# A change to a kernel

A Trainium2 kernel in Tile. Each change is traced through the code before it is run; then its result is given, and at the end why.

## The inputs

From the reference program:

~~~python
D_MODEL = 1024
BATCH = 1
SEQ = 512
DEPTH = 1
HG_HEADS = 8
HG_DK = 128
HG_DV = D_MODEL // HG_HEADS
HG_CHUNK = 32
NSA_HEADS = 8
NSA_GROUPS = 2
NSA_REP = NSA_HEADS // NSA_GROUPS
NSA_DK = 128
NSA_DV = 128
CMP_BLOCK = 32
CMP_STRIDE = 16
CMP_HIDDEN = 128
SLC_BLOCK = 64
SLC_TOPK = 16
WINDOW = 512
Q_BLOCK = 64
FORCE_SCORE = 1e4
REL_BUCKETS = 32
REL_MAX_DIST = 128
N_GROUPS = 4
EXP_PER_GROUP = 8
N_EXPERTS = N_GROUPS * EXP_PER_GROUP
TOPK_IN_GROUP = 2
D_EXPERT = D_MODEL // 2
MOE_BLOCK = 128
ALPHA = (2 * DEPTH) ** 0.25
BETA = (8 * DEPTH) ** -0.25
SPLITS = (HG_HEADS * HG_DK, HG_HEADS * HG_DK, HG_HEADS * HG_DV, HG_HEADS * HG_DV,
          NSA_HEADS * NSA_DK,
          NSA_GROUPS * NSA_DK, NSA_GROUPS * NSA_DV,
          NSA_GROUPS * NSA_DK, NSA_GROUPS * NSA_DV,
          NSA_GROUPS * NSA_DK, NSA_GROUPS * NSA_DV,
          3 * NSA_HEADS, D_MODEL, D_MODEL)
D_IN = sum(SPLITS)
CHUNK = 64
N_MIXERS = 4
N_HEADS = 16
HEAD_DIM = D_MODEL // N_HEADS
def setup_inputs(seed=0):
    out = dict(first_inputs(seed))
    for name, value in second_inputs(seed + 1).items():
        if name != "x":
            out[name + "_2"] = value
    return out
def setup_inputs(seed=0):
    import zlib
    import numpy as np
    out = dict(_drawn_inputs(seed))
    spreads = {}
    factors = {'b_in': 5.6,
     'hg_lb_logits': 4.167,
     'hg_norm_w': 4.765,
     'cmp_pos_k': 8.0,
     'cmp_w1_k': 3.786,
     'cmp_b1_k': 64.0,
     'cmp_w2_k': 4.246,
     'cmp_pos_v': 6.76,
     'cmp_b1_v': 34.875,
     'rel_bias': 3.037,
     'router_grp_b': 22.815,
     'router_exp_b': 16.789}
    for name, (base, spread) in spreads.items():
        noise = np.random.default_rng([zlib.crc32(name.encode()), seed]).standard_normal(out[name].shape)
        drawn = base * np.exp(spread * noise) if base else spread * noise
        out[name] = __import__('jax').numpy.asarray(drawn.astype(out[name].dtype))
    for name, factor in factors.items():
        out[name] = (out[name] * factor).astype(out[name].dtype)
    return out
~~~

## The kernel

This version passes the check below. Parts that the changes do not touch are left out, as marked.

~~~python
import math
from contextlib import ExitStack
import numpy as np
import concourse.bass as bass
import concourse.tile as tile
from concourse import mybir
from concourse.masks import make_identity
F32 = mybir.dt.float32
F32R = mybir.dt.float32r
BF = mybir.dt.bfloat16
I32 = mybir.dt.int32
U8 = mybir.dt.uint8
# ... lines 13 to 16 left out
DRAM = bass.MemoryType.DRAM
NEG = -1e30
def AP(t, off, ap):
    return bass.AP(tensor=t.tensor, offset=t.offset + off, ap=ap)
class G:
    pass
def consts(g, pool, wpool):
    nc = g.nc
    g.ident = pool.tile([128, 128], F32, name="ident")
# ... lines 26 to 32 left out
    g.ws = WS(g, wpool, 3, 4)
class Parts:
    def __init__(self, tiles, h):
        self.tiles, self.h = tiles, h
    def __getitem__(self, ix):
        return self.tiles[ix[1] // self.h][(ix[0], ix[1] % self.h) + ix[2:]]
class WS:
    def __init__(self, g, pool, nraw, nhi):
        self.g, self.pool, self.nraw, self.nhi = g, pool, nraw, nhi
    def raw(self, a, b):
        return self.pool.tile([128, a, b], F32, tag="raw", name="raw", bufs=self.nraw)
    def load(self, a, b, src, queue=None):
        raw = self.raw(a, b)
        (queue or self.g.nc.sync).dma_start(raw, src)
        return raw
    def half(self, rv, a, b):
        nc = self.g.nc
        hi = self.pool.tile([128, a, b], F32R, tag="whi", name="whi", bufs=self.nhi)
        lo = self.pool.tile([128, a, b], F32R, tag="wlo", name="wlo", bufs=self.nhi)
        self.last_hi = nc.scalar.activation(hi, rv, AF.Copy)
        self.last = nc.vector.tensor_tensor(lo, rv, hi.bitcast(F32), op=ALU.subtract)
        return hi, lo
# ... lines 55 to 60 left out
def mm3(nc, ps, terms):
    n = len(terms)
    for i, (lh, ll, rh, rl) in enumerate(terms):
        nc.tensor.matmul(ps, lh, rh, start=(i == 0), stop=False)
        nc.tensor.matmul(ps, lh, rl, start=False, stop=False)
        last = nc.tensor.matmul(ps, ll, rh, start=False, stop=(i == n - 1))
# ... lines 67 to 70 left out
        for ps, t in zip(pss, terms):
# ... lines 72 to 78 left out
def rms_diag(g, pool, x, i, keep=None, jtag=("junk", 2)):
# ... lines 80 to 82 left out
    nc.scalar.activation(junk, x, AF.Square, accum_out=ss)
    g.last_sqrt = nc.scalar.activation(ss, ss, AF.Sqrt, bias=g.eps6, scale=1.0 / 1024)
    nc.vector.reciprocal(ss, ss)
    dg = (keep or pool).tile([128, 128], F32, name="dg", tag="dg", bufs=4)
    nc.vector.tensor_scalar(dg, g.ident, ss, None, op0=ALU.mult)
# ... lines 88 to 91 left out
        ps = [pp.tile([128, 4, 128], F32, name="tps", tag=t, bufs=b) for t, b in ptags]
# ... lines 93 to 103 left out
NOV = 16
SWAP, EARLY = 8, 3
def layer_norm_stats(g, pool, x, tag):
    nc = g.nc
    st = pool.tile([128, 2, 6], F32, name=tag + "st", tag=tag + "st", bufs=2)
    nc.vector.bn_stats(st[:, 0], x[:, 0:512])
    nc.vector.bn_stats(st[:, 1], x[:, 512:1024])
    mv = pool.tile([128, 3], F32, name=tag + "mv", tag=tag + "mv", bufs=4)
# ... lines 112 to 116 left out
def layer_norm(g, pool, x, total, gain, bias, out, tag, accum=None):
    nc = g.nc
    mv = pool.tile([128, 2], F32, name=tag + "mv", tag=tag + "mv", bufs=4)
    if total.shape[1] == 2:
        nc.vector.tensor_scalar(mv[:, 0:1], total[:, 0:1], total[:, 1:2], -1.0 / 1024, op0=ALU.add, op1=ALU.mult)
    else:
        nc.vector.tensor_scalar(mv[:, 0:1], total, -1.0 / 1024, None, op0=ALU.mult)
    junk = pool.tile([128, 1024], F32, name="ljunk", tag="ljunk", bufs=1)
    nc.scalar.activation(junk, x, AF.Square, bias=mv[:, 0:1], accum_out=mv[:, 1:2])
    g.last_sqrt = nc.scalar.activation(mv[:, 1:2], mv[:, 1:2], AF.Sqrt, bias=g.eps5, scale=1.0 / 1024)
    nc.vector.scalar_tensor_tensor(out, x, mv[:, 0:1], gain, op0=ALU.add, op1=ALU.mult)
    nc.vector.reciprocal(mv[:, 1:2], mv[:, 1:2])
    nc.vector.scalar_tensor_tensor(out, out, mv[:, 1:2], bias, op0=ALU.mult, op1=ALU.add,
                                   **({} if accum is None else {"accum_out": accum}))
    return mv
# ... lines 132 to 135 left out
def route_state(g, pool):
    nc = g.nc
    r = g.route = G()
    r.row = pool.tile([128, 2, 4], F32, name="row")
    r.rowi = pool.tile([128, 2, 4], I32, name="rowi")
    r.c = pool.tile([128, 2, 4], F32, name="comb")
    r.eb = pool.tile([128, NOV], F32, name="eb")
    r.nov = pool.tile([128, 1], I32, name="nov")
    r.at = pool.tile([128, 32], I32, name="at")
    r.obase = pool.tile([128, 1], F32, name="obase")
    r.iot = iota(g, pool, [128, 128], [[1, 128]], "iot")
    r.pidx = iota(g, pool, [128, 1], [[0, 1]], "pidx", 1)
    r.II = pool.tile([128, 64], F32, name="II")
    nc.vector.tensor_tensor(r.II, g.ident[:, 0:64], g.ident[:, 64:128], op=ALU.add)
class Front:
    def __init__(self, g, pool, work, pp, ptags, x1d, sc2, sh2, mods, w_rg, w_re, b_rg, b_re):
        nc = g.nc
        self.g, self.pool, self.work, self.pp, self.ptags, self.x1d = g, pool, work, pp, ptags, x1d
# ... lines 154 to 190 left out
    def tile(self, i, x, total, h2):
        g, pool, pp = self.g, self.work, self.pp
        nc = g.nc
        nc.gpsimd.dma_start(self.x1d[128 * i:128 * i + 128], x)
        t = pool.tile([128, 8, 128], F32, name="h2T", tag="h2T", bufs=1)
        for q in range(2):
            ps = pp.tile([128, 4, 128], F32, name="rt", tag=self.ptags[2], bufs=self.ptags[3])
            for k in range(4):
                nc.tensor.transpose(ps[:, k], x[:, 4 * q + k:1024:8], g.ident)
            nc.scalar.copy(t[:, 4 * q:4 * q + 4], ps)
        for k in range(8):
            nc.tensor.matmul(self.lps[:, i], t[:, k], self.w_r[:, k, 0:36], start=(k == 0), stop=(k == 7))
        mv = layer_norm(g, pool, x, total, self.sc2, self.sh2, h2, "h2")
        lg = self.lg[:, i]
        nc.vector.scalar_tensor_tensor(lg, self.uv[:, 0], mv[:, 0:1], self.lps[:, i], op0=ALU.mult, op1=ALU.add)
        nc.vector.scalar_tensor_tensor(lg, lg, mv[:, 1:2], self.uv[:, 1], op0=ALU.mult, op1=ALU.add)
def router(g, f, pp, ptag, pbufs):
# ... lines 208 to 210 left out
    def first_max(src, n, name):
        m = rp.tile([128, 4], F32, name=name + "m")
        nc.vector.tensor_reduce(m, src, axis=AX.X, op=ALU.max)
        d = rp.tile([128, 4, n], F32, name=name + "d")
        nc.vector.tensor_tensor(d, src, m[:, :, None].to_broadcast([128, 4, n]), op=ALU.subtract)
        ib = f.i8[:, None, 0:n].to_broadcast([128, 4, n])
        eq = rp.tile([128, 4, n], F32, name=name + "eq")
        nc.vector.scalar_tensor_tensor(eq, d, 0.0, ib, op0=ALU.is_equal, op1=ALU.mult)
        mi = rp.tile([128, 4], F32, name=name + "mi")
        nc.vector.tensor_reduce(mi, eq, axis=AX.X, op=ALU.min)
        oh = rp.tile([128, 4, n], F32, name=name + "oh")
        nc.vector.tensor_tensor(oh, ib, mi[:, :, None].to_broadcast([128, 4, n]), op=ALU.is_equal)
        return m, d, oh
    gm, gd, ohg = first_max(gl, 4, "g")
    sel = rp.tile([128, 4, 4, 8], F32, name="sel")
    nc.vector.tensor_tensor(sel, el.rearrange("p i (g e) -> p i g e", g=4),
                            ohg[:, :, :, None].to_broadcast([128, 4, 4, 8]), op=ALU.mult)
    ing = rp.tile([128, 4, 8], F32, name="ing")
    nc.vector.tensor_reduce(ing, sel.rearrange("p i g e -> p i e g"), axis=AX.X, op=ALU.add)
    m1, _, oh1 = first_max(ing, 8, "a")
    in2 = rp.tile([128, 4, 8], F32, name="in2")
    nc.vector.scalar_tensor_tensor(in2, oh1, -3e38, ing, op0=ALU.mult, op1=ALU.add)
    m2, _, oh2 = first_max(in2, 8, "b")
    OH = rp.tile([128, 2, 4, 32], F32, name="OH")
    for j, oh in enumerate((oh1, oh2)):
        nc.vector.tensor_tensor(OH[:, j].rearrange("p i (g e) -> p i g e", g=4),
                                ohg[:, :, :, None].to_broadcast([128, 4, 4, 8]),
                                oh[:, :, None, :].to_broadcast([128, 4, 4, 8]), op=ALU.mult)
# ... lines 239 to 248 left out
    nc.vector.tensor_tensor(gt, rps[:, 4, :, None].to_broadcast([128, 32, 7]),
                            f.c64[:, None, :].to_broadcast([128, 32, 7]), op=ALU.is_gt)
    nb = rp.tile([128, 32], F32, name="nb")
    nc.vector.tensor_reduce(nb, gt, axis=AX.X, op=ALU.add)
# ... lines 253 to 258 left out
    nc.vector.scalar_tensor_tensor(T, rps[:, 0:4], 64.0, D[:, None, :].to_broadcast([128, 4, 32]),
                                   op0=ALU.is_ge, op1=ALU.mult)
    R = rp.tile([128, 4, 32], F32, name="R")
    nc.vector.tensor_tensor(R, rps[:, 0:4], f.e64[:, None, :].to_broadcast([128, 4, 32]), op=ALU.add)
    nc.vector.tensor_tensor(T, T, R, op=ALU.add)
    nc.vector.tensor_tensor(OH, OH, T[:, None].to_broadcast([128, 2, 4, 32]), op=ALU.mult)
    nc.vector.tensor_reduce(r.row, OH, axis=AX.X, op=ALU.add)
    def rest():
        x, ok, dx = (rp.tile([128, 1], F32, name=n) for n in ("swx", "swo", "swd"))
        le, at = gt[:, :, 0], gt[:, :, 1]
        nc.vector.tensor_scalar(le, cum, 0.0, None, op0=ALU.is_le)
        nc.vector.tensor_reduce(x, le, axis=AX.X, op=ALU.add)
        nc.vector.tensor_scalar(ok, x, EARLY - 0.5, None, op0=ALU.is_gt)
        nc.vector.tensor_scalar(le[:, 0:1], x, 31.5, None, op0=ALU.is_lt)
# ... lines 273 to 276 left out
        nc.vector.tensor_scalar(at, r.iot[:, 0:32], x, None, op0=ALU.is_equal)
        nc.vector.scalar_tensor_tensor(at, r.iot[:, 0:32], float(SWAP), at, op0=ALU.is_equal, op1=ALU.subtract)
        nc.vector.tensor_scalar(dx, dx, -1.0, None, op0=ALU.mult)
        nc.vector.scalar_tensor_tensor(at, at, dx, r.iot[:, 0:32], op0=ALU.mult, op1=ALU.add)
        nc.vector.tensor_copy(r.at, at)
        nc.vector.tensor_scalar(dx, dx, -64.0, None, op0=ALU.mult)
        x64 = rp.tile([128, 1], F32, name="swx64")
        nc.vector.tensor_scalar(x64, x, 64.0, None, op0=ALU.mult)
        lt = rp.tile([128, NOV, 32], F32, name="lt")
        ro, mv = lt[:, 0, 0:8].rearrange("p (a b) -> p a b", a=2), lt[:, 1:3, 0:8].rearrange("p q (a b) -> p q a b", a=2)
        for q, first in enumerate((x64, 64.0 * SWAP)):
            nc.vector.tensor_scalar(ro, r.row, first, None, op0=ALU.subtract)
            nc.vector.tensor_scalar(mv[:, q], ro, 0.0, None, op0=ALU.is_ge)
# ... lines 290 to 296 stand in the diff
        nc.vector.tensor_reduce(gs, ge, axis=AX.X, op=ALU.add)
        e2 = rp.tile([128, 4], F32, name="e2")
        nc.vector.tensor_tensor(e2, m2, m1, op=ALU.subtract)
        nc.scalar.activation(e2, e2, AF.Exp)
        den = rp.tile([128, 4], F32, name="den")
        nc.vector.scalar_tensor_tensor(den, e2, 1.0, gs, op0=ALU.add, op1=ALU.mult)
        nc.vector.reciprocal(r.c[:, 0], den)
        nc.vector.tensor_tensor(r.c[:, 1], r.c[:, 0], e2, op=ALU.mult)
        nc.vector.tensor_scalar(r.obase, ok, 64.0, 1984.0, op0=ALU.mult, op1=ALU.add)
        ib = rp.tile([128, NOV], F32, name="ibo")
        nc.vector.tensor_scalar(ib, f.ib, ok, -1.0, op0=ALU.add, op1=ALU.add)
        nc.vector.tensor_tensor(lt, cum[:, None, :].to_broadcast([128, NOV, 32]),
                                ib[:, :, None].to_broadcast([128, NOV, 32]), op=ALU.is_le)
        nc.vector.tensor_reduce(r.eb, lt, axis=AX.X, op=ALU.add)
        nc.vector.tensor_scalar(r.eb, r.eb, 31.0, None, op0=ALU.min)
        nx = rp.tile([128, 1], F32, name="nx")
# ... lines 313 to 318 stand in the diff
    def add(self, pool, bufs):
        self.ring += [(pool, bufs)] * bufs
    def alloc(self, own=False):
        while True:
            pool, bufs = self.ring[self.n % len(self.ring)]
            self.n += 1
            if not (own and pool is self.g.ws.pool):
                break
        if pool is self.g.ws.pool:
            return self.g.ws.raw(4, 512)
        return pool.tile([128, 4, 512], F32, tag="xraw", name="xraw", bufs=bufs)
    def at(self, e):
        if e not in self.regs:
            r = self.g.route
            self.regs[e] = self.g.nc.values_load(r.at[0:1, e:e + 1], engines=[mybir.EngineType.SP], min_val=0, max_val=31,
                                                 skip_runtime_bounds_check_because="a permutation of 0 .. 31")
        return self.regs[e]
    def fetch(self, e, j):
        w = self.w[j][e:e + 1] if e < EARLY else self.w[j][bass.ds(self.at(e), 1)]
        v = w.rearrange("e (p h k) n -> (e h) p (k n)", p=128, h=2)
        self.fetched.add((e, j))
        for h in range(2):
            t = self.alloc()
            self.g.nc.sync.dma_start(t.rearrange("p k n -> p (k n)"), v[h])
            self.raws[e, j, h] = t
def t2_early(g, pool, w1, w3, w2):
    st = g.stream = Stream(g, w1, w3, w2)
    st.add(pool, 6)
    st.add(g.ws.pool, g.ws.nraw)
    for e, j in ((0, 0), (0, 1), (1, 0), (0, 2)):
        st.fetch(e, j)
def t2_ahead(g):
    st = g.stream
    for n in (4, 1):
        st.add(g.es2.enter_context(g.tc.tile_pool(name="t2late%d" % n, bufs=1, side="right", reuse_waits="tile")), n)
    for e, j in ((1, 1), (2, 0), (1, 2)):
        st.fetch(e, j)
def t2(g, yscr, x1d, g2, ln2g_, ln2b_, ahead):
    nc, tc, ws, r, st = g.nc, g.tc, g.ws, g.route, g.stream
    alloc, raws, pre = st.alloc, st.raws, []
    es = g.es2
    with es:
        pp = es.enter_context(tc.tile_pool(name="t2p", bufs=1, space=PSUM))
        g.xs_.close()
        ee = es.enter_context(ExitStack())
        ep = ee.enter_context(tc.tile_pool(name="t2e", bufs=1))
        g2t = ep.tile([128, 512], F32, name="g2t")
        for nh in range(2):
            nc.gpsimd.dma_start(g2t[64 * nh:64 * nh + 64], AP(g2, 512 * nh, [[0, 64], [1, 512]]))
        def gather(nblk, base, between=None):
            n = nblk * 64
            rb = ep.tile([128, 2, 4], F32, name="rb", tag="rb", bufs=2)
            if isinstance(base, int):
                nc.vector.tensor_scalar(rb, r.row, float(-base), None, op0=ALU.add)
            else:
                nc.vector.tensor_scalar(rb, r.row, base, None, op0=ALU.subtract)
            oh = ep.tile([128, 4, 128], F32, name="oh", tag="oh", bufs=1)
            for i in range(4):
                o1 = ep.tile([128, 128], F32, name="o1", tag="o1", bufs=2)
                nc.vector.tensor_scalar(o1[:, :n], r.iot[:, :n], rb[:, 0, i:i + 1], None, op0=ALU.is_equal)
                last = nc.vector.scalar_tensor_tensor(oh[:, i, :n], r.iot[:, :n], rb[:, 1, i:i + 1], o1[:, :n],
                                                      op0=ALU.is_equal, op1=ALU.add)
            if between is not None:
                between(last)
            xg = ep.tile([128, 8 * nblk, 2, 64], F32R, name="xg", tag="xg%d" % nblk, bufs=nblk)
            def step(s):
                ps = pp.tile([128, 8, 64], F32, name="gps", tag="gps", bufs=2)
                for k in range(8 // nblk):
                    for i in range(4):
                        nc.tensor.matmul(ps[:, k * nblk:k * nblk + nblk], g.h2[:, i, 8 // nblk * s + k:1024:8], oh[:, i, :n],
                                         start=(i == 0), stop=(i == 3))
                hi, lo = (xg[:, 8 * s:8 * s + 8, q] for q in range(2))
                nc.scalar.copy(hi, ps)
                with tc.issue_after(ws.last.ins) if pre else ExitStack():
                    nc.vector.tensor_tensor(lo, ps, hi.bitcast(F32), op=ALU.subtract)
            return xg.rearrange("p (k b) q n -> p k b q n", b=nblk) if nblk == 2 else xg[:, :, None], step
        def half(raw, j, h):
            if h % 2 == 0:
                raws[None] = raw(j, h // 2)
            return ws.half(raws[None][:, 2 * (h % 2):2 * (h % 2) + 2], 2, 512)
        def up(xs, raw, j, ahead=None):
            nxt = []
            pss = [pp.tile([128, 512], F32, name="A", tag="A", bufs=3) for _ in xs]
            for h in range(4):
                hi, lo = pre.pop(0) if pre else half(raw, j, h)
                for ps, (xg, b) in zip(pss, xs):
                    for kk in range(2):
                        k = 2 * h + kk
                        s = xg[:, k, b].rearrange("p q n -> p (q n)")
                        nc.tensor.matmul(ps, s, hi[:, kk], start=(k == 0), stop=False)
                        nc.tensor.matmul(ps, s, lo[:, kk], start=False, stop=(k == 7))
                if ahead:
                    nxt.append(half(*ahead, h))
            pre.extend(nxt)
            ts = []
            for ps in pss:
                ts.append(ep.tile([128, 512], F32, name="ab%d" % j, tag="ab%d" % j, bufs=2))
                with tc.issue_after(ws.last_hi.ins) if ahead else ExitStack():
                    nc.scalar.copy(ts[-1], ps)
            return ts
        def act(a, b):
            gt = pp.tile([128, 2, 4, 64], F32, name="gt", tag="gt", bufs=1)
            for j, t in enumerate((a, b)):
                for f in range(4):
                    nc.tensor.matmul(gt[:, j, f], t[:, f:512:4], r.II, start=True, stop=True)
            sg = ep.tile([128, 4, 64], F32, name="sg", tag="sg", bufs=2)
            nc.scalar.activation(sg, gt[:, 0], AF.Silu)
            nc.vector.tensor_tensor(sg, sg, gt[:, 1], op=ALU.mult)
            return sg
        def down(sgs, raw, stores, order=False):
            yps = [pp.tile([128, 512], F32, name="yp", tag="yp", bufs=2) for _ in sgs]
            for h in range(2):
                w = raw(2, h)
                for yp, sg in zip(yps, sgs):
                    for ff in range(2):
                        f = 2 * h + ff
                        for nh in range(2):
# ... lines 436 to 445 stand in the diff
            nc.vector.tensor_scalar(ixf[:, 0:1], ixf[:, 0:1], 2.0, None, op0=ALU.mult)
            nc.vector.tensor_scalar(ixf[:, 1:2], ixf[:, 0:1], 1.0, None, op0=ALU.add)
            ix = ep.tile([128, 2], I32, name="ix", tag="ix", bufs=2)
            nc.vector.tensor_copy(ix, ixf)
            def one(j, h, t=t):
                t = alloc() if t is None else t
                wv = st.w[j].rearrange("e (p h k) n -> (e p h) (k n)", p=128, h=2)
                nc.gpsimd.indirect_dma_start(out=t.rearrange("p k n -> p (k n)"), out_offset=None, in_=wv,
                                             in_offset=bass.IndirectOffsetOnAxis(ap=ix[:, h:h + 1], axis=0))
# ... lines 455 to 460 stand in the diff
        xgs = {}
        def raw(e):
            def get(j, h):
                if (e, j, h) not in raws:
                    if j == 1 and e and (e - 1, 2) not in st.fetched:
                        st.fetch(e - 1, 2)
                    st.fetch(e, j)
                return shaped(j, raws.pop((e, j, h)))
            return get
        def feed(e):
            q, b = e // 2, e % 2
            if e == SWAP - 2:
                xgs[None], step = gather(1, 2048)
                step(0)
            if q == 15:
                return
            if b == 0:
                xgs[q + 1], xgs["step"] = gather(2, (e + 2) * 64)
# ... lines 479 to 498 stand in the diff
            nc.sync.dma_start(t, AP(v, 0, [[0, 128], [1, 1024]]))
        xa = [alloc(True) for _ in range(2)]
        for q in range(2):
# ... lines 502 to 530 stand in the diff
            dg = fp.tile([128, 2, 2, 128], F32, name="dgc")
            for j in range(2):
                for i in range(2):
                    nc.vector.tensor_scalar(dg[:, j, i], g.ident, r.c[:, j, 2 * i + 1:2 * i + 2], None, op0=ALU.mult)
            g.dg2 = []
            for i in range(4):
                a = xa[i // 2].rearrange("p k n -> p (k n)")[:, 1024 * (i % 2):1024 * (i % 2) + 1024]
                yy = []
                for j in range(2):
                    t = fp.tile([128, 1024], F32, name="fy", tag="fy", bufs=8)
                    last = nc.gpsimd.indirect_dma_start(
                        out=t, out_offset=None, in_=yscr,
# ... lines 543 to 561 stand in the diff
    return x2
HQ, HF, HI, HGT, NQ = 0, 1024, 2048, 3072, 4096
KC, VC, KS, VS, KW, VW, NG, MGH, MGN = 5120, 5376, 5632, 5888, 6144, 6400, 6656, 6680, 7704
def per_partition(g, cp, lp, pp, lists, name):
    nc = g.nc
    rows = sum(it[3] for it in lists)
    pt = cp.tile([128, rows], F32, name=name)
    t = lp.tile([128, 128], F32, name="ptr" + name)
    out, r = {}, 0
    for eng, src, off, cnt, names in lists:
        eng.dma_start(t[r:r + cnt], AP(src, off, [[128, cnt], [1, 128]]))
# ... lines 573 to 575 left out
    ps = pp.tile([128, 512], F32, name="ptp", tag="pj", bufs=3)
    nc.tensor.transpose(ps[:, :rows], t[:rows], g.ident[:rows, :rows])
    nc.scalar.activation(pt, ps[:, :rows], AF.Copy)
    return out
class Ada:
    def __init__(self, g, pool, pp, ptag="pj", pbufs=3):
        self.g, self.pool, self.pp, self.ptag, self.pbufs = g, pool, pp, ptag, pbufs
        self.queue, self.rows, self.raw = [], 2, None
    def act(self, c, name):
        nc = self.g.nc
        t = self.g.cp.tile([128, 8], F32, name=name)
        nc.sync.dma_start(t, c.rearrange("o (p k) -> p (o k)", p=128))
        s = self.g.cp.tile([128, 8], F32, name=name + "s")
        nc.scalar.activation(s, t, AF.Silu)
        return s
    def acc(self, w, s, v, h, rows=None, raw=None):
        nc = self.g.nc
        rows, raw = rows or self.rows, raw or self.raw
# ... lines 594 to 596 left out
        for k0 in range(0, 8, rows):
            r = raw() if raw else self.pool.tile([128, rows, 512], F32, name="araw", tag="araw", bufs=2)
            nc.sync.dma_start(r, wv[:, k0:k0 + rows, c0:c0 + 512])
            for k in range(k0, k0 + rows):
# ... lines 601 to 604 left out
                if k % 2 or self.raw:
# ... lines 606 to 610 left out
        ps = self.pp.tile([128, 512], F32, name="adp", tag=self.ptag, bufs=self.pbufs)
# ... lines 612 to 617 left out
    def first(self, pool, s, parts):
        nc = self.g.nc
        ps = self.pp.tile([128, 512], F32, name="adp", tag="ho", bufs=1)
        for v, (raws, b, dst, add) in enumerate(parts):
            a = pool.tile([128, 512], F32, name="sacc", tag="sacc", bufs=2)
            for k in range(8):
                r, c = raws[k // 4][:, k % 4], s[:, k:k + 1]
# ... lines 625 to 631 left out
        def last():
            for v, (raws, b, dst, add) in enumerate(parts):
                self.last = nc.vector.scalar_tensor_tensor(dst, ps[:, 4 * v:4 * v + 4], add, b, op0=ALU.add, op1=ALU.add)
        return last
    def row(self, w, s, v, h, b, dst, add, mul=None):
# ... lines 637 to 643 left out
        ps = self.pp.tile([128, 512], F32, name="adr", tag=self.ptag, bufs=self.pbufs)
# ... lines 645 to 659 left out
    for n, v, add in (("g1", 2, 1.0), ("sc2", 4, 1.0), ("sh2", 3, 0.0), ("g2", 5, 1.0)):
# ... lines 661 to 676 left out
def t1(g, d):
    nc, tc = g.nc, g.tc
    top = ExitStack()
    with top:
        pp = top.enter_context(tc.tile_pool(name="t1p", bufs=1, space=PSUM))
# ... lines 682 to 691 left out
        xp = ex.enter_context(tc.tile_pool(name="t1x", bufs=1))
# ... lines 693 to 704 left out
        ws = g.ws
        w_in = d.w_in[0].rearrange("(k p) n -> p k n", p=128)
        w_ada, raws = d.ada_w[0].rearrange("(p k) n -> p k n", p=128), []
# ... lines 708 to 728 left out
        for i in range(4):
            mv = layer_norm_stats(g, xp, xs[i], "l0")
# ... lines 731 to 746 left out
        last = [sums(0), sums(1)]
# ... lines 748 to 758 left out
        oh = xp.tile([33, 1024], F32, name="boh")
# ... lines 760 to 774 left out
        with tc.issue_after(ada.last.ins):
# ... lines 776 to 789 left out
        def feat(whi, wlo, f):
            pump()
            ps = pp.tile([128, 512], F32, tag="pj", name="pj", bufs=3)
            s = slice(f * 128, f * 128 + 128)
            mm3(nc, ps, [(whi[:, k, s], wlo[:, k, s], hhi[:, k], hlo[:, k]) for k in range(8)])
            return ps
        def tok(whi, wlo, i, n, ps):
            if i % 2:
                pump()
            s = slice(i * 128, i * 128 + 128)
# ... lines 800 to 811 left out
        nc.gpsimd.affine_select(out=flag, in_=flag, pattern=[[0, 1]], compare_op=ALU.is_ge, fill=0.0, base=-31,
                                channel_multiplier=1)
        bv = kp.tile([128, 2, 280], F32, name="bv")
        nc.gpsimd.dma_start(bv[:, 0, 0:256], AP(b_in, VS, [[0, 128], [1, 256]]))
        nc.gpsimd.dma_start(bv[:, 1], AP(b_in, VW, [[0, 128], [1, 280]]))
        def side_proj(q):
# ... lines 818 to 822 left out
            else:
                nm, col = (("vs", VS), ("vw", VW))[q - 2]
                w = ws.get(8, 256, w_in[:, :, col:col + 256])
                for i2 in range(2):
# ... lines 827 to 829 left out
                    nc.vector.tensor_tensor(vv[nm][:, 2 * i2:2 * i2 + 2], ps,
                                            bv[:, q - 2:q - 1, 0:256].to_broadcast([128, 2, 256]), op=ALU.add)
        with tc.tile_pool(name="t1g", bufs=1) as gp:
            mask = gp.tile([128, 128], I32, name="hmask")
            nc.gpsimd.memset(mask, 1)
            nc.gpsimd.affine_select(out=mask, in_=mask, pattern=[[1, 128]], compare_op=ALU.is_ge, fill=0, base=0,
# ... lines 836 to 839 left out
            st = gp.tile([128, 512], F32, name="st")
            nc.gpsimd.memset(st, 0.0)
            d0 = gp.tile([128, 4, 4], F32, name="d0")
            nc.gpsimd.memset(d0, 0.0)
            d1 = gp.tile([128, 4, 4], F32, name="d1")
            nc.gpsimd.memset(d1, 0.0)
            nc.gpsimd.memset(d1[:, :, 0:1], 1.0)
# ... lines 847 to 854 stand in the diff
                fs = []
                if pr:
                    fw = ws.get(8, 256, w_in[:, :, HF + 256 * pr:HF + 256 * pr + 256])
                else:
                    pss = [pp.tile([128, 512], F32, tag="pj", name="pj", bufs=3) for _ in range(2)]
                    mm3_by_k(nc, pss, [[(first[0][:, k, s], first[1][:, k, s], hhi[:, k], hlo[:, k]) for k in range(8)]
                                       for s in (slice(0, 128), slice(128, 256))])
                for f in range(2):
# ... lines 863 to 867 left out
                    nc.scalar.activation(ft[:, 0:512], ft[:, 0:512], AF.Identity, scale=om[:, h:h + 1],
                                         bias=lb[:, h:h + 1])
                    kk = gp.tile([128, 512], F32, name="kk", tag="kk", bufs=1)
                    nc.scalar.activation(kk, ft[:, 0:512], AF.Identity, scale=-1.0, bias=1.0)
                    nc.vector.tensor_copy(st[:, 0::32], ft[:, 0:512:32])
                    nc.vector.memset(ft[:, 0:512:32], 0.0)
                    F = gp.tile([128, 512], F32, name="F", tag="F", bufs=2)
                    nc.vector.tensor_tensor_scan(F, ft[:, 0:512], st, 0.0, op0=ALU.mult, op1=ALU.add)
# ... lines 876 to 880 left out
                    nc.vector.tensor_tensor(AP(K, 128, [p0, [640, 4], [160, 4], [1, 32]]), kv,
                                            E.rearrange("p (t c s) -> p t c s", t=4, c=4), op=ALU.mult)
                    D = F[:, 31::32].rearrange("p (t c) -> p t c", c=4)
                    for c in range(1, 4):
                        nc.vector.tensor_tensor(K[:, :, c + 1, 0:32 * c], K[:, :, c, 0:32 * c],
                                                D[:, :, c:c + 1].to_broadcast([128, 4, 32 * c]), op=ALU.mult)
                    R = gp.tile([128, 512], F32, name="R", tag="ER", bufs=1)
                    nc.vector.reciprocal(R, F)
                    nc.vector.tensor_tensor(AP(K, 0, [p0, [640, 4], [160, 4], [1, 32]]), kv,
# ... lines 890 to 896 left out
                    fs.append((F, K, P, P4))
                qw = ws.get(8, 256, w_in[:, :, HQ + 256 * pr:HQ + 256 * pr + 256])
                qs = []
                for f in range(2):
# ... lines 901 to 905 left out
                    nc.vector.tensor_tensor(qx, qin[:, 128:512].rearrange("p (t c s) -> p t c s", t=3, c=4),
                                            fs[f][2][:, 1:4, 0:4, None].to_broadcast([128, 3, 4, 32]), op=ALU.mult)
                    qs.append((qin, qx))
                wh, wl = ws.get(8, 256, w_in[:, :, HI + 256 * pr:HI + 256 * pr + 256])
                v = gp.tile([128, 4, 256], F32, name="v", tag="v", bufs=2)
                for i2 in range(2):
# ... lines 912 to 914 left out
                    nc.vector.tensor_tensor(v[:, 2 * i2:2 * i2 + 2], ps,
                                            bhi[:, None].to_broadcast([128, 2, 256]), op=ALU.add)
                gw = ws.get(8, 256, w_in[:, :, HGT + 256 * pr:HGT + 256 * pr + 256])
                gs = []
                for f in range(2):
# ... lines 920 to 922 left out
                    gs.append(sg)
                side_proj(pr)
                for f in range(2):
# ... lines 926 to 929 left out
                    for tt in range(3):
                        nc.tensor.transpose(kt[:, tt], K[:, tt, 4], g.ident)
                    ku = gp.tile([128, 3, 128], F32, name="ku", tag="ku", bufs=2)
                    nc.scalar.activation(ku, kt, AF.Copy)
                    A = pp.tile([128, 4, 128], F32, name="hA", tag="b0", bufs=2)
# ... lines 935 to 961 left out
                    on = gp.tile([128, 4, 128], F32, name="on", tag="on", bufs=1)
# ... lines 963 to 974 left out
        with tc.tile_pool(name="t1c", bufs=1) as cpo:
# ... lines 976 to 1001 left out
            gps = pp.tile([128, 512], F32, tag="pj", name="pj", bufs=3)
# ... lines 1003 to 1041 left out
        with tc.tile_pool(name="t1q", bufs=1) as qp:
# ... lines 1043 to 1049 left out
            for pr in range(4):
# ... lines 1051 to 1055 left out
                for f in range(2):
# ... lines 1057 to 1081 left out
                    last = ("kw", 3)
                    for br, (kn, vn) in enumerate((("ks", "vs"), ("kw", "vw"))):
                        for i in range(4):
# ... lines 1085 to 1092 left out
                            nc.scalar.activation(P[:, :n], P[:, :n], AF.Exp, scale=-1.0, bias=mn[:, 0:1],
                                                 accum_out=mn[:, 1:2])
# ... lines 1095 to 1118 left out
        with tc.tile_pool(name="t1mm", bufs=1) as tp_:
# ... lines 1120 to 1156 left out
def finish_t1(g, d, pp, mhi, mlo, em):
    nc, tc, ws, m = g.nc, g.tc, g.ws, g.mod
# ... lines 1159 to 1163 left out
    raw = [ws.load(8, 256, wo[:, :, 256 * c:256 * c + 256]) for c in range(3)]
# ... lines 1165 to 1169 left out
    xp = eq.enter_context(tc.tile_pool(name="x1q", bufs=1))
# ... lines 1171 to 1180 left out
    tot = xp.tile([128, 4, 5], F32, name="tot")
    tot2 = xp.tile([128, 4], F32, name="tot2")
    def product(i, c):
        s, cs, xi = slice(128 * i, 128 * i + 128), slice(256 * c, 256 * c + 256), x1[:, i]
        ps = pp.tile([128, 256], F32, tag="pj", name="pj", bufs=3)
        hi, lo = w[c]
        last = mm3(nc, ps, [(mhi[:, k, s], mlo[:, k, s], hi[:, k], lo[:, k]) for k in range(8)])
# ... lines 1188 to 1193 left out
        nc.vector.scalar_tensor_tensor(xi[:, cs], xi[:, cs], 2.0 ** 0.25, y, op0=ALU.mult, op1=ALU.add,
                                       accum_out=t[:, q:q + 1])
# ... lines 1196 to 1217 left out
def qkv_raw(ws, n, v, queue):
    grp, m = n // 3, n % 3
    raw = ws.raw(8, 256)
# ... lines 1221 to 1230 left out
def t3(g, x2, raws, w_qkv, w_o, w_in, w_out, out):
    nc, tc, ws, mod = g.nc, g.tc, g.ws, g.mod
    es = ExitStack()
    with es:
        pp = es.enter_context(tc.tile_pool(name="t3p", bufs=1, space=PSUM))
# ... lines 1236 to 1245 left out
        with tc.tile_pool(name="t3n", bufs=1) as np_:
            dg = g.dg2
# ... lines 1248 to 1361 left out
        if True:
            def out_stage(bp, wfetch, terms, nk, gv, rsname, dst_fn):
# ... lines 1364 to 1367 left out
                for nh in range(2):
# ... lines 1369 to 1375 left out
                    k, late = 0, []
# ... lines 1377 to 1386 left out
                    for i in range(4):
                        for t in late:
                            mm(t[0], i, *t[1:])
                        junk = bp.tile([128, 512], F32, name="yjunk", tag="yjunk", bufs=2)
                        nc.scalar.activation(junk, ps[i], AF.Square, accum_out=ss[:, i, nh:nh + 1])
                        nc.vector.tensor_tensor(y[:, i, c], ps[i], G_[:, c], op=ALU.mult)
                        if nh:
                            rs = bp.tile([128, 1], F32, name=rsname, tag="yrs", bufs=4)
                            nc.vector.tensor_tensor(rs, ss[:, i, 0:1], ss[:, i, 1:2], op=ALU.add)
                            nc.scalar.activation(rs, rs, AF.Sqrt, bias=g.eps6, scale=1.0 / 1024)
                            nc.vector.reciprocal(rs, rs)
                            nc.vector.scalar_tensor_tensor(x2[:, i], y[:, i], rs, x2[:, i], op0=ALU.mult, op1=ALU.add)
# ... lines 1399 to 1405 left out
            cp, dg = ec.enter_context(tc.tile_pool(name="t3c", bufs=1, side="right")), []
            out_stage(bp, lambda k, kn, nh: ws.get(kn, 512, wo_v[:, k:k + kn, nh * 512:nh * 512 + 512]),
                      lambda k, i: (ohi[:, k, 128 * i:128 * i + 128], olo[:, k, 128 * i:128 * i + 128]),
                      8, mod.gm, "rs1", lambda i: dg.append(rms_diag(g, cp, x2[:, i], i)))
            transposed(g, cp, pp, x2, dg, mod.Af, mod.Bf, hhi, hlo, ptags)
# ... lines 1411 to 1416 left out
            for c in range(11):
                gh, gl = ws.get(8, 256, wi_v[:, :, c * 256:c * 256 + 256])
                uh, ul = ws.get(8, 256, wi_v[:, :, 2816 + c * 256:2816 + c * 256 + 256])
                for f in range(2):
                    s = slice(f * 128, f * 128 + 128)
# ... lines 1422 to 1437 left out
            out_stage(bp, lambda k, kn, nh: ws.get(kn, 512, wf_v[:, k:k + kn, nh * 512:nh * 512 + 512]),
                      lambda k, i: (ahi[:, k, 128 * i:128 * i + 128], alo[:, k, 128 * i:128 * i + 128]),
                      22, mod.gf, "rs2", lambda i: nc.sync.dma_start(outv[:, i], x2[:, i]))
# ... lines 1441 to 1446 left out
def bucket_onehot():
# ... lines 1448 to 1452 left out
    oh = np.zeros((33, 1024), np.float32)
    oh[np.where(dist < 0, 32, b), np.arange(1024)] = 1
    return oh
def program(tc, d, out):
    g = G()
    g.tc, g.nc = tc, tc.nc
    g.xs_ = ExitStack()
    with tc.tile_pool(name="c", bufs=1) as cp, tc.tile_pool(name="w", bufs=1, side="right", reuse_waits="tile") as wp, \
            tc.tile_pool(name="dd", bufs=1, space=DRAM) as dp, ExitStack() as g.xo_:
        g.cp = cp
# ... lines 1463 to 1469 stand in the diff
        for j, n in enumerate(("g1", "sc2", "sh2", "g2", "gm", "gf")):
            setattr(m, n, md[j:j + 1])
        for n in ("Am", "Bm", "Af", "Bf"):
            setattr(m, n, cp.tile([128, 8], F32, name=n))
        t1(g, d)
        raws = []
        x2 = t2(g, g.yscr, g.x1d, m.g2, d.ln2_g[0], d.ln2_b[0],
                lambda: raws.extend(t3_ahead(g, d.sb_w_qkv_2[0])))
        t3(g, x2, raws, d.sb_w_qkv_2[0], d.sb_w_o_2[0], d.ffn_w_in_2[0], d.ffn_w_out_2[0], out[0])
# ... lines 1479 to 1493 left out
~~~

## The check

Each version is built for the chip and then run in the instruction-level simulator with its race detector on. The run must end, and the outputs must be finite and agree with the reference within bounds. A version can fail by a data race, a semaphore race, a deadlock, NaN or inf, wrong values, a read of memory that it has not written, or a refusal by the build. The simulator fills memory that was never written with NaN and refuses most reads of bytes that still belong to an earlier tile. Tile gives a tile its slot at its first write; tiles of one tag take their slots in the order in which the code first writes them, while other ready work may be reordered; a deadlock over slots is found when the kernel is built.

## Change 1, to the kernel above

~~~diff
--- before.py
+++ after.py
@@ -290,7 +290,11 @@
             nc.vector.scalar_tensor_tensor(mv[:, q], ro, 64.0, mv[:, q], op0=ALU.is_lt, op1=ALU.mult)
         nc.vector.tensor_tensor(ro, mv[:, 0], mv[:, 1], op=ALU.subtract)
         nc.vector.scalar_tensor_tensor(r.row, ro, dx, r.row, op0=ALU.mult, op1=ALU.add)
-        nc.vector.tensor_copy(r.rowi, r.row)
+        nc.vector.tensor_scalar(ro, r.row, 31 * 64.0, None, op0=ALU.is_ge)
+        nc.vector.scalar_tensor_tensor(ro, r.row, 32 * 64.0, ro, op0=ALU.is_lt, op1=ALU.mult)
+        nc.vector.tensor_scalar(mv[:, 0], r.row, -1.0, (32 + NOV) * 64.0, op0=ALU.mult, op1=ALU.add)
+        nc.vector.tensor_tensor(ro, ro, mv[:, 0], op=ALU.mult)
+        nc.vector.tensor_tensor(r.rowi, ro, r.row, op=ALU.add)
         ge = rp.tile([128, 4, 4], F32, name="ge")
         nc.scalar.activation(ge, gd, AF.Exp)
         gs = rp.tile([128, 4], F32, name="gs")
@@ -313,6 +317,7 @@
         nc.vector.tensor_scalar(nx, cum[:, 31:32], ok, 0.0, op0=ALU.subtract, op1=ALU.max)
         nc.vector.tensor_copy(r.nov, nx)
     rest()
+CUT = 16
 class Stream:
     def __init__(self, g, w1, w3, w2):
         self.g, self.w, self.raws, self.ring, self.n, self.regs, self.fetched = g, (w1, w3, w2), {}, [], 0, {}, set()
@@ -436,10 +441,11 @@
                             nc.tensor.matmul(yp[64 * nh:64 * nh + 64], sg[:, f], w[:, ff, 512 * nh:512 * nh + 512],
                                              start=(f == 0), stop=(f == 3))
             for yp, store in zip(yps, stores):
-                y = ep.tile([128, 512], F32, name="y", tag="y", bufs=3)
+                y = ep.tile([128, 512], F32, name="y", tag="y", bufs=3) if callable(store) else store
                 with tc.issue_after(ws.last.ins) if order else ExitStack():
                     nc.vector.tensor_tensor(y, yp, g2t, op=ALU.mult)
-                store(y)
+                if callable(store):
+                    store(y)
         def indirect_weights(ebcol, t=None):
             ixf = ep.tile([128, 2], F32, name="ixf", tag="ixf", bufs=2)
             nc.vector.tensor_scalar(ixf[:, 0:1], ebcol, 128.0, r.pidx, op0=ALU.mult, op1=ALU.add)
@@ -455,6 +461,8 @@
                 return t
             return one
         def store_at(row):
+            if row == 31 * 64:
+                return y31
             return lambda y: nc.gpsimd.dma_start(yscr[row:row + 64].rearrange("r (h n) -> h r n", h=2), y)
         def shaped(j, t):
             return t.rearrange("p (a b) n -> p a (b n)", b=2) if j == 2 else t
@@ -479,20 +487,70 @@
             xgs["step"](b)
         def sources(e):
             return [(xgs[e // 2], e % 2)] + ([(xgs[None], 0)] if e == SWAP else [])
+        def onehot_last():
+            rb = ep.tile([128, 2, 4], F32, name="rb", tag="rb", bufs=2)
+            nc.vector.tensor_scalar(rb, r.row, -31.0 * 64, None, op0=ALU.add)
+            oh = ep.tile([128, 4, 128], F32, name="oh", tag="oh", bufs=1)
+            for i in range(4):
+                o1 = ep.tile([128, 128], F32, name="o1", tag="o1", bufs=2)
+                for j, t in enumerate((o1[:, 0:64], o1[:, 64:128])):
+                    nc.vector.tensor_scalar(t, r.iot[:, 0:64], rb[:, j, i:i + 1], r.c[:, j, i:i + 1],
+                                            op0=ALU.is_equal, op1=ALU.mult)
+                for q in range(2):
+                    nc.vector.tensor_tensor(oh[:, i, 64 * q:64 * q + 64], o1[:, 0:64], o1[:, 64:128], op=ALU.add)
+            ps = pp.tile([128, 4, 128], F32, name="ohp", tag="gps", bufs=2)
+            for i in range(4):
+                nc.tensor.transpose(ps[:, i], oh[:, i], g.ident)
+            t = alloc(True).rearrange("p k n -> p (k n)")
+            oht = t[:, 0:512].rearrange("p (i n) -> p i n", i=4)
+            nc.scalar.copy(oht, ps)
+            return oht, t[:, 512:1024]
         def first(last):
             with tc.issue_after(last.ins):
                 pre.extend(half(raw(0), 0, h) for h in range(4))
+        def general():
+            lraw = alloc(True)
+            nrun = nc.values_load(r.nov[0:1, 0:1], min_val=0, max_val=NOV - 1)
+            with tc.For_i(0, nrun, 1):
+                nc.vector.tensor_scalar(r.obase, r.obase, 64.0, None, op0=ALU.add)
+                ebn = ep.tile([128, NOV], F32, name="ebn", tag="ebn")
+                nc.vector.tensor_copy(ebn[:, 0:NOV - 1], r.eb[:, 1:NOV])
+                nc.vector.tensor_copy(r.eb[:, 0:NOV - 1], ebn[:, 0:NOV - 1])
+                one = indirect_weights(r.eb[:, 0:1], lraw)
+                xg, step = gather(1, r.obase)
+                step(0)
+                def store_dyn(y):
+                    iyf = ep.tile([128, 1], F32, name="iyf", tag="iyf")
+                    nc.vector.tensor_tensor(iyf, r.obase, r.pidx, op=ALU.add)
+                    nc.vector.tensor_scalar(iyf, iyf, 2.0, None, op0=ALU.mult)
+                    nc.vector.tensor_scalar(iyf[64:128], iyf[64:128], -127.0, None, op0=ALU.add)
+                    iy = ep.tile([128, 1], I32, name="iy", tag="iy")
+                    nc.vector.tensor_copy(iy, iyf)
+                    nc.gpsimd.indirect_dma_start(out=yscr.rearrange("r (h n) -> (r h) n", h=2),
+                                                 out_offset=bass.IndirectOffsetOnAxis(ap=iy, axis=0),
+                                                 in_=y, in_offset=None)
+                def raw(j, h):
+                    return shaped(j, one(j, h))
+                down([act(*(up([(xg, 0)], raw, j)[0] for j in range(2)))], raw, [store_dyn])
         xgs[0], step = gather(2, 0, first)
         for k in range(2):
             step(k)
-        a = up(sources(0), raw(0), 0, (raw(0), 1))
         for e in range(32):
-            b = up(sources(e), raw(e), 1, (raw(e + 1), 0) if e < 31 else None)
+            if e in (0, CUT):
+                if e:
+                    for n, j in ((e, 0), (e, 1), (e + 1, 0), (e, 2)):
+                        st.fetch(n, j)
+                    general()
+                a = up(sources(e), raw(e), 0, (raw(e), 1))
+            more = e + 1 not in (CUT, 32)
+            b = up(sources(e), raw(e), 1, (raw(e + 1), 0) if more else None)
             s_ = [act(*t) for t in zip(a, b)]
             feed(e)
-            if e < 31:
+            if more:
                 a = up(sources(e + 1), raw(e + 1), 0, (raw(e + 1), 1))
-            down(s_, raw(e), [store_at(64 * e), store_at(2048)][:len(s_)], e < 31)
+            down(s_, raw(e), [store_at(64 * e), store_at(2048)][:len(s_)], more)
+            if e == 28:
+                oht, y31 = onehot_last()
         lnt = alloc(True).rearrange("p k n -> p (k n)")
         ln2g, ln2b = lnt[:, 0:1024], lnt[:, 1024:2048]
         for t, v in ((ln2g, ln2g_), (ln2b, ln2b_)):
@@ -502,29 +560,6 @@
             nc.sync.dma_start(xa[q].rearrange("p k n -> p (k n)").rearrange("p (i n) -> p i n", i=2),
                               x1d[256 * q:256 * q + 256].rearrange("(i p) n -> p i n", p=128))
             nc.scalar.activation(xa[q], xa[q], AF.Copy, scale=2.0 ** 0.25)
-        lraw = alloc(True)
-        nrun = nc.values_load(r.nov[0:1, 0:1], min_val=0, max_val=NOV - 1)
-        with tc.For_i(0, nrun, 1):
-            nc.vector.tensor_scalar(r.obase, r.obase, 64.0, None, op0=ALU.add)
-            ebn = ep.tile([128, NOV], F32, name="ebn", tag="ebn")
-            nc.vector.tensor_copy(ebn[:, 0:NOV - 1], r.eb[:, 1:NOV])
-            nc.vector.tensor_copy(r.eb[:, 0:NOV - 1], ebn[:, 0:NOV - 1])
-            one = indirect_weights(r.eb[:, 0:1], lraw)
-            xg, step = gather(1, r.obase)
-            step(0)
-            def store_dyn(y):
-                iyf = ep.tile([128, 1], F32, name="iyf", tag="iyf")
-                nc.vector.tensor_tensor(iyf, r.obase, r.pidx, op=ALU.add)
-                nc.vector.tensor_scalar(iyf, iyf, 2.0, None, op0=ALU.mult)
-                nc.vector.tensor_scalar(iyf[64:128], iyf[64:128], -127.0, None, op0=ALU.add)
-                iy = ep.tile([128, 1], I32, name="iy", tag="iy")
-                nc.vector.tensor_copy(iy, iyf)
-                nc.gpsimd.indirect_dma_start(out=yscr.rearrange("r (h n) -> (r h) n", h=2),
-                                             out_offset=bass.IndirectOffsetOnAxis(ap=iy, axis=0),
-                                             in_=y, in_offset=None)
-            def raw(j, h):
-                return shaped(j, one(j, h))
-            down([act(*(up([(xg, 0)], raw, j)[0] for j in range(2)))], raw, [store_dyn])
         ee.close()
         x2 = g.h2
         with tc.tile_pool(name="t2f", bufs=1) as fp:
@@ -543,19 +578,19 @@
                         in_offset=bass.IndirectOffsetOnAxis(ap=r.rowi[:, j, i:i + 1], axis=0))
                     yy.append(t)
                 tot = fp.tile([128, 2], F32, name="tot", tag="tot", bufs=4)
-                if i % 2:
-                    for nh in range(2):
-                        s = slice(512 * nh, 512 * nh + 512)
-                        ps = pp.tile([128, 512], F32, name="cps", tag="A", bufs=3)
+                if i % 2 == 0:
+                    for j in range(2):
+                        nc.vector.scalar_tensor_tensor(a, yy[j], r.c[:, j, i:i + 1], a, op0=ALU.mult, op1=ALU.add)
+                for nh in range(2):
+                    s, p = slice(512 * nh, 512 * nh + 512), slice(64 * nh, 64 * nh + 64)
+                    ps = pp.tile([128, 512], F32, name="cps", tag="A", bufs=3)
+                    if i % 2:
                         for j in range(2):
-                            nc.tensor.matmul(ps, dg[:, j, i // 2], yy[j][:, s], start=(j == 0), stop=(j == 1))
-                        nc.vector.scalar_tensor_tensor(a[:, s], ps, 1.0, a[:, s], op0=ALU.mult, op1=ALU.add,
-                                                       accum_out=tot[:, nh:nh + 1])
-                else:
-                    nc.vector.scalar_tensor_tensor(a, yy[0], r.c[:, 0, i:i + 1], a, op0=ALU.mult, op1=ALU.add)
-                    nc.vector.scalar_tensor_tensor(a, yy[1], r.c[:, 1, i:i + 1], a, op0=ALU.mult, op1=ALU.add,
-                                                   accum_out=tot[:, 0:1])
-                layer_norm(g, fp, a, tot if i % 2 else tot[:, 0:1], ln2g, ln2b, x2[:, i], "l2")
+                            nc.tensor.matmul(ps, dg[:, j, i // 2], yy[j][:, s], start=(j == 0), stop=False)
+                    nc.tensor.matmul(ps, oht[p, i], y31[p], start=(i % 2 == 0), stop=True)
+                    nc.vector.scalar_tensor_tensor(a[:, s], ps, 1.0, a[:, s], op0=ALU.mult, op1=ALU.add,
+                                                   accum_out=tot[:, nh:nh + 1])
+                layer_norm(g, fp, a, tot, ln2g, ln2b, x2[:, i], "l2")
                 g.dg2.append(rms_diag(g, fp, x2[:, i], i, g.xpool, ("ljunk", 1)))
             with tc.issue_after(last.ins):
                 ahead()
@@ -847,8 +882,8 @@
             attm = [gp.tile([128, 4, 128], F32, name="attm%d" % q) for q in range(2)]
             for q in range(2):
                 nc.gpsimd.memset(attm[q], 0.0)
-            nc.gpsimd.dma_start(g.yscr[2112:].rearrange("(p r) (a n) -> p (r a) n", p=120, n=512),
-                                attm[0][0:120].rearrange("p a b -> p (a b)")[:, None, :].to_broadcast([120, 16, 512]))
+            nc.gpsimd.dma_start(g.yscr[2112:].rearrange("(p r) (a n) -> p (r a) n", p=128, n=512),
+                                attm[0].rearrange("p a b -> p (a b)")[:, None, :].to_broadcast([128, 16, 512]))
             for pr in range(4):
                 bhi = gp.tile([128, 256], F32, name="bhi", tag="bhi", bufs=1)
                 nc.gpsimd.dma_start(bhi, AP(b_in, HI + 256 * pr, [[0, 128], [1, 256]]))
@@ -1463,7 +1498,7 @@
         consts(g, cp, wp)
         route_state(g, cp)
         g.vbias = dp.tile([8, 1024], F32, name="vbias")
-        g.yscr = dp.tile([(32 + NOV) * 64, 1024], F32, name="yscr")
+        g.yscr = dp.tile([(33 + NOV) * 64, 1024], F32, name="yscr")
         g.x1d = dp.tile([512, 1024], F32, name="x1d")
         md = dp.tile([6, 1024], F32, name="md")
         m = g.mod = G()
~~~

### Trace

1. The hunks, in order.
- `rest`: `r.rowi` becomes `r.row`, except that rows 1984..2047 map to 3072; `ro` and `mv[:, 0]` (views of `lt`) are scratch.
- `CUT = 16`.
- `down`: `y` may be a given view instead of a tile of tag "y".
- `store_at(1984)` returns `y31`.
- `onehot_last`: tags "rb", "oh", "o1", PSUM tag "gps", one ring tile.
- `general()`: the `For_i` moves to e = 16, after four `st.fetch` calls; the lookahead breaks there.
- The old loop is removed.
- Combine: an added matmul `oht[p, i]`, `y31[p]` into PSUM tag "A".
- The zero fill grows to 128 partitions.
- `yscr` grows to 49 × 64 = 3136 rows.

2. Does the gather read only written rows? For row 1990: `ro` = 1, `mv[:, 0]` = 3072 − 1990 = 1082, sum 3072. For row 100 or 2050, `ro` = 0 and the row is kept. `lt` is rewritten only later, on the same engine. The fill covers `yscr[2112:]`, 1024 rows: p = 128, r = 8, a = 2, so 16 × 512 per partition, matching `[128, 16, 512]`. Row 3072 is zero. Rows 1984..2047 are never written now, and no `rowi` names them. The gather's source is still `in_=yscr` whole; how the simulator treats unread NaN rows of an indirect source is something the Trainium skill does not say. The I32 output of a VectorE `tensor_tensor` converts exact integers below 2^24. The loop's `obase` is at most 2048 + 15 × 64 = 3008, inside the tensor.

3. Is the name `raw` right? Inside `general`, `def raw(j, h)` is local, so the outer `raw(e)` survives for e ≥ 16. `y31` is bound at e = 28 and first read by `store_at(64 * 31)` at e = 31. `store_at(2048)` returns a lambda, cut off by `[:len(s_)]` except at e = `SWAP`.

4. The expert loop by hand.
- e = 0: `a = up(..., 0, (raw(0), 1))`, as before.
- e = 15: `more` is false; `up` for j = 1 pops four halves and adds none, so `pre` is empty. `feed(15)` has q = 7, b = 1 and runs `step(1)` into `xgs[8]`. `raw(15)` for j = 2 is not in `raws`, since the prefetch belongs to `get` of (16, 1); `get` fetches it itself.
- e = 16: fetches (16,0), (16,1), (17,0), (16,2), then the loop, then `up` computes its own halves. Later `get(1, 0)` for e = 17 finds (16, 2) in `st.fetched` and does not refetch.
- e = 31: `more` is false, as with the old `e < 31`.
Every weight is fetched once and consumed.

5. Can slots deadlock around the loop? The ring has 6 + 3 + 4 + 1 = 14 entries. At e = 16 eight fetched tiles and `lraw` are live: nine consecutive entries, or up to twelve if `alloc(True)` skips the three `ws` entries, still under 14. Everything fetched earlier was consumed by `down` at e = 15. In the body, `gather(1, ...)` uses tag "xg1" (bufs 1, last read at e = 8), while `xgs[8]` sits under "xg2". Tags "A", "yp", "whi", "wlo", "ab0" hold nothing across the loop. `one(j, h)` rewrites the single `lraw`, each time after its readers, as Tile tracks.

6. `lraw` is an ordinary ring tile, now followed by further allocations of its tag; its last reader is inside the loop, so it is released afterwards. `r.nov`, `r.eb` and `r.obase` are written in `rest()`, earlier. `r.obase` has no printed reader after the loop.

7. The ring after e = 28, whose tile `t` lives until the combine. Before `onehot_last`, (29,0), (28,2), (29,1) are fetched. After it come (30,0), (29,2), (30,1), (31,0), (30,2), (31,1), (31,2): 14 allocations, then `lnt` and two `xa`. That is 17 or more steps on a ring of 14, so the tag of `t` comes round while `t` is live. Does that block?

8. The position decides. Fetch allocations: 32 × 6 = 192 in all, 14 of them after `t`, so 178 before, plus `lraw`. The first eight are made on the 9-entry ring (n = 0..7), and n counts on. Before `lraw`: experts 0..15 give 96, plus 8, so n = 104; 104 mod 14 = 6, a `ws` entry. `alloc(True)` skips 6, 7, 8 and takes n = 107, index 9; n becomes 108. Another 178 − 104 = 74 fetches give n = 182; 182 mod 14 = 0. So `t` is in the early pool, 6 slots.

9. Early pool after `t` (T0, index 0): indices 1..5 take (30,0) twice, (29,2) twice, (30,1) h0. Indices 6..13 take the next eight. n = 196, index 0, is the 14th fetch, (31,2) h1. Then `lnt` n = 197, `xa` n = 198, 199. Slots come from a free pool, so the peak counts: T0, (31,2) h1, `lnt`, two `xa` make five long-lived tiles in six slots, and the five earlier tiles are released by e = 30 without depending on these. No cycle forms.

10. `ee.close()` closes `ep` only; `oht` and `y31` are ring bytes, so they remain valid in the combine. The temporaries in `ep` are consumed before. `oh` (bufs 1) was last read by `step(1)` at e = 29? `feed(28)` gathers `xgs[15]` with b = 0 and creates an `oh` tile; `xgs["step"](1)` runs in `feed(29)` and reads that `oh` again: `oh[:, i, :n]` in `step`.

11. Following that. `onehot_last` runs at the end of e = 28 and allocates `ep.tile(..., tag="oh", bufs=1)`. Its first write needs the only slot, released after `step(1)` of e = 29 finishes its matmuls. Do those depend on `onehot_last`? They write a "gps" tile traced after `ohp`, same tag, bufs 2. Tiles of one tag are first written in the order the code writes them: `ohp`, first written by `nc.tensor.transpose(ps[:, i], oh[:, i], g.ident)`, precedes the "gps" tile of `step(1)`. So the transpose waits for the new `oh`, the new `oh` waits for the old `oh`'s release, the release waits for `step(1)`'s matmuls, and those wait behind the transpose. The cycle is closed, on every schedule.

12. The rest, briefly. The transposed `oh` puts slot s on partitions s and 64 + s; `y31` holds column half nh on partitions 64·nh, so `oht[p, i]` with `y31[p]` share start partitions and K = 64. For odd i the 64-row matmul follows full-array matmuls into the same bank, a possible row-tile conflict, reached only in a run. For even i, `start=True` opens a fresh tile per nh, and `tot` gets both columns.

13. Weighing. The slot cycle of step 11 between tags "oh" and "gps" follows from printed lines and is found at build time, before the possible bank conflict of step 12 or the unwritten rows of step 2 could be met. The forecast is a deadlock reported by the build.

Verdict before the run: it deadlocks (chance of passing: 6 in 100).

### Result

The version deadlocked.

~~~text
DeadlockException: Deadlock detected!
Tile oh_11234 (needed by I-11238, InstTensorTensor from kernel.py::500) is waiting for a slot of tag 'oh' (without tag= or offset=, a tile's tag is its name) of pool 't2e' (bufs=1); all of that tag's slots are held by oh_11144.
Tile o1_11245 (needed by I-11246, InstTensorScalarPtr from kernel.py::497) is waiting for a slot of tag 'o1' (without tag= or offset=, a tile's tag is its name) of pool 't2e' (bufs=2); all of that tag's slots are held by o1_11235, o1_11240.
If the tiles on a line above must be live at the same time, raise bufs= for their tag or give some of them another tag.
  line 1525, in kernel: with tile.TileContext(nc) as tc:
~~~

## Trying a fix

Step 11 found it: `oh_11144` is the one-hot `feed(28)` gathered, still owed to `step(1)`; `oh_11234`, first written by I-11238, wants its slot, and `o1_11245` queues behind `o1_11235` and `o1_11240`. `onehot_last` must follow `feed(29)`, the last `step`; moving it needs no extra SBUF.

~~~diff
--- before.py
+++ after.py
@@ -550,5 +550,5 @@
                 a = up(sources(e + 1), raw(e + 1), 0, (raw(e + 1), 1))
             down(s_, raw(e), [store_at(64 * e), store_at(2048)][:len(s_)], more)
-            if e == 28:
+            if e == 29:
                 oht, y31 = onehot_last()
         lnt = alloc(True).rearrange("p k n -> p (k n)")
~~~

After `feed(29)` no gather or `step` remains, so the old `oh` is released without waiting on `ohp`, and `y31` is bound before e = 31. The ring tile moves to n = 191, index 9; eight fetches follow, then `lnt` and `xa[0]` take indices 4 and 5, and `xa[1]` shares the four-slot pool at index 9 with one live tile. Remaining risks are the unwritten rows 1984 to 2047 of the gather source and the 64-row matmuls; they keep the odds moderate. Chance of passing: 60 in 100.

The patched version gave wrong values.

~~~text
output 0 (1, 512, 1024): relative error 2.330e-02 (under 2e-2 is asked for); farthest at (0, 479, 227): 0.8346876502037048 for 1.4595412015914917
~~~

### A second try, on top of the first

The deadlock is gone; the first cause was right, and a second fault it hid now shows: relative error 2.330e-02 against 2e-2. `half` keeps one current tile in `raws[None]`, replaced only for even h. At e = 0, `first` has filled `pre`, so `up` pops. At e = 16, `pre` is empty, and `up` calls `half(raw, j, h)` and `half(*ahead, h)` in turn. For h = 0 the second call leaves the tile of (16, 1) in `raws[None]`; h = 1 then takes its half of the first matrix from that tile, and h = 3 repeats this. Half of that weight is wrong. The change's added `a = up(...)` at `CUT` sets it off. A repair must fill `pre` after `general()`, as `first` does; inside the loop `up` has no `ahead`.

~~~diff
--- before.py
+++ after.py
@@ -542,4 +542,5 @@
                         st.fetch(n, j)
                     general()
+                    pre.extend(half(raw(e), 0, h) for h in range(4))
                 a = up(sources(e), raw(e), 0, (raw(e), 1))
             more = e + 1 not in (CUT, 32)
~~~

With four halves in `pre`, `up` at e = 16 pops each one and only the `ahead` calls touch `raws[None]`, as at e = 0. The four halves fill the four "whi" and "wlo" slots, and each look-ahead half follows the matmuls of the one it replaces, so no slot cycle is added. Both tiles of (16, 0) are already fetched. The first try's run ended with finite output and no race, which leaves chiefly another wrong value as the risk. Chance of passing: 91 in 100.

The patched version passed the check.

The run confirms the two edits together; the first alone cleared the deadlock, and the patched version was not run on a chip. The patch cures both faults; `onehot_last` runs one expert later. Neither "must" holds: another tag for the new `oh`, or a key `raws[None, j]`, could serve. The "Remaining risks" of the first try missed `raws[None]`. `up` still needs `pre` filled whenever `ahead` is given.

## Why change 1 failed

A `bufs=1` tag frees its slot after its tile's last reader, so no tile that this reader waits on may need the next one; the check's slot rules decide it. Before, each `gather` came after the last `step` of the one before.

A single current entry serves one stream at a time. That rule is in `half`; before, `first` and the unbroken lookahead kept `pre` filled.

On a chip. The build stops while the instructions are being ordered, so no program exists and nothing reaches a chip.

The trace in hindsight. Steps 10 and 11 decided the build fault.

Step 4 is false at "Every weight is fetched once and consumed": at e = 16 the first matrix's rows 2:4 in both (16, 0) tiles went unread, as the wrong values and the second try bear out.

The counts of steps 8 and 9 hold for `t` allocated at the end of e = 28; the patched version allocates it at n = 191. Its pass shows that the check accepts the unwritten rows of step 2 and the shared bank of step 12; for a chip, the pass does not settle the bank.

To carry over. When a change allocates another tile under a tag whose slots may all be held, here `oh` with `bufs=1`, find the last reader of the tile that holds the slot, including a closure such as `step` called on a later loop trip, and check that neither it nor anything it waits on needs the new tile; tracing that reader before the new tile's first write, as the patch does, is one way. When a change restarts a lookahead, check that what the first start filled beforehand, here `pre`, is filled again, or that the restart works without it.
